# A change to a kernel

A Trainium2 kernel in Tile. Each change is traced through the code before it is run; then its result is given, and at the end why.

## The inputs

From the reference program:

~~~python
D_MODEL = 1024
BATCH = 1
SEQ = 256
DEPTH = 1
GRID_W = 64
CTX_LEN = 256
ATTN_WIDTH = 512
N_HEADS = 8
N_KV_HEADS = 2
HEAD_DIM = ATTN_WIDTH // N_HEADS
KV_REP = N_HEADS // N_KV_HEADS
KV_WIDTH = N_KV_HEADS * HEAD_DIM
CONV_WIDTH = D_MODEL - ATTN_WIDTH
CONV_HEADS = 8
CONV_K = 3
MIX_WIDTH = ATTN_WIDTH + CONV_WIDTH
IN_COLS = ATTN_WIDTH + 2 * KV_WIDTH + 3 * CONV_WIDTH
ROPE_THETA = 10000.0
ROPE_AXIS_DIM = HEAD_DIM // 2
ROPE_FREQS = ROPE_AXIS_DIM // 2
Q_BLOCK = 128
N_GROUPS = 4
EXPERTS_PER_GROUP = 8
N_EXPERTS = N_GROUPS * EXPERTS_PER_GROUP
TOP_K = 2
D_EXPERT = 768
MOE_BLOCK = 128
N_MOD = 6
EPS = 1e-6
CHUNK = 64
D_FF = 2816
FFN_RES_WEIGHT = 0.5
ADA_SUBLAYERS = 3
ADA_WIDTH = ADA_SUBLAYERS * 3 * D_MODEL
MLA_HEADS = 8
MLA_Q_RANK = 256
MLA_KV_RANK = 128
MLA_NOPE = 64
MLA_ROPE = 32
MLA_V = 64
CA_HEADS = 8
CA_HEAD_DIM = 64
CA_LEFT_CHUNKS = 8
CA_BAND = CA_LEFT_CHUNKS + 1
MAX_REL_DIST = 256
CA_WIDTH = CA_HEADS * CA_HEAD_DIM
NEG_INF = -1e30
def setup_inputs(seed=0):
    out = dict(first_inputs(seed))
    for name, value in second_inputs(seed + 1).items():
        if name != "x":
            out[name + "_2"] = value
    return out
def setup_inputs(seed=0):
    import zlib
    import numpy as np
    out = dict(_drawn_inputs(seed))
    spreads = {}
    factors = {'norm1_g': 4.949,
     'q_norm_g': 8.0,
     'k_norm_g': 8.0,
     'attn_out_g': 6.32,
     'conv_out_g': 8.0,
     'norm2_g': 4.715,
     'final_g': 2.836,
     'mla_q_norm_2': 8.0,
     'mla_kv_norm_2': 2.829,
     'rel_bias_2': 4.384,
     'ffn2_norm_2': 3.848}
    for name, (base, spread) in spreads.items():
        noise = np.random.default_rng([zlib.crc32(name.encode()), seed]).standard_normal(out[name].shape)
        drawn = base * np.exp(spread * noise) if base else spread * noise
        out[name] = __import__('jax').numpy.asarray(drawn.astype(out[name].dtype))
    for name, factor in factors.items():
        out[name] = (out[name] * factor).astype(out[name].dtype)
    return out
~~~

## The kernel

This version passes the check below. Parts that the changes do not touch are left out, as marked.

~~~python
import math
from contextlib import ExitStack
import numpy as np
import concourse.bass as bass
import concourse.tile as tile
from concourse import mybir
from concourse.bass import ds
from concourse._compat import with_exitstack
F32 = mybir.dt.float32
F32R = mybir.dt.float32r
I32 = mybir.dt.int32
AF = mybir.ActivationFunctionType
OP = mybir.AluOpType
AX = mybir.AxisListType
PSUM = bass.MemoryType.PSUM
DRAM = bass.MemoryType.DRAM
P = 128
D = 1024
KD = D // P
T = 256
EPS = 1e-6
NEG = -1e30
THETA = 10000.0
SCRATCH = 1024
_COLS = {}
def _const_table():
    parts = []
    def add(name, a):
        a = np.asarray(a, np.float32)
        _COLS[name] = (sum(p.shape[1] for p in parts), a.shape[1])
        parts.append(a)
# ... lines 32 to 50 left out
    return np.concatenate(parts, axis=1).astype(np.float32), n_keep
CONST, N_KEEP = _const_table()
_VEC = {}
def _layout(inputs):
    parts = []
    def add(name, *vs):
        a = np.concatenate([np.reshape(v, (-1, P)) for v in vs], axis=0).T
        _VEC[name] = (sum(p.shape[1] for p in parts), a.shape[1])
        parts.append(a)
    I = inputs
# ... lines 61 to 79 left out
    wgr = np.concatenate([I["w_group"][0], I["w_router"][0]], axis=1)
    wgr = np.reshape(wgr, (KD, P, 36)).transpose(1, 0, 2)
# ... lines 82 to 89 left out
def tile_kernel(ctx: ExitStack, tc: tile.TileContext, A: dict, out: bass.AP, dbg=None):
    nc = tc.nc
    SB = dict(reuse_waits="tile")
    def dump(name, t):
        if dbg and name in dbg:
            nc.sync.dma_start(dbg[name], t)
    psum = {}
    def cut(**tags):
        if psum:
            psum["stack"].close()
        psum.clear()
        psum["stack"] = ExitStack()
        ctx.push(psum["stack"].__exit__)
        psum["pool"] = psum["stack"].enter_context(
            tc.tile_pool(name="psum_" + "_".join(tags), bufs=1, space=PSUM, **SB))
        psum["tags"] = tags
    def bank(tag, name):
        return psum["pool"].tile([P, 512], F32, tag=tag, bufs=psum["tags"][tag], name=name)
    def acc_bank(name="acc"):
        return bank("acc", name)
    def mm_bank(name="mm"):
        return bank("mm", name)
    def tp_bank(name="tp"):
        return bank("tp", name)
    cut(mm=6, tp=2)
    def split(hi, lo, src, eng=None):
        nc.scalar.copy(hi, src)
        (eng or nc.vector).tensor_tensor(lo, src, hi.bitcast(F32), op=OP.subtract)
    def mm3(o, sh, sl, mh, ml, start, stop):
        nc.tensor.matmul(o, sh, mh, start=start, stop=False)
        nc.tensor.matmul(o, sh, ml, start=False, stop=False)
        nc.tensor.matmul(o, sl, mh, start=False, stop=stop)
    keep = ctx.enter_context(tc.tile_pool(name="keep", bufs=1))
    small = ctx.enter_context(tc.tile_pool(name="small", bufs=2))
    K = keep.tile([P, N_KEEP], F32, name="K")
    nc.scalar.dma_start(K, A["konst"][:, 0:N_KEEP])
    def kc(name):
        o, n = _COLS[name]
        return K[:, o:o + n]
    ident = kc("ident")
    NV = sum(n for _, n in _VEC.values())
    VEC = keep.tile([P, NV], F32, name="VEC")
    nc.sync.dma_start(VEC, A["vec"])
    def gcol(name):
        o, n = _VEC[name]
        return VEC[:, o:o + n]
    eps = keep.tile([P, 1], F32, name="eps")
    nc.vector.memset(eps, EPS)
    ones = keep.tile([P, P], F32, name="ones")
    nc.gpsimd.memset(ones, 1.0)
    S24 = keep.tile([P, 24], F32, name="S24")
    nc.scalar.activation(S24, VEC[:, 0:24], AF.Silu)
    sc1_, sc2_ = S24[:, 0:8], S24[:, 16:24]
    X = keep.tile([P, 2, D], F32, name="X")
    mods = keep.tile([P, 6, KD], F32, name="mods")
    wides = {}
    def open_wide():
        wides["stack"] = ExitStack()
        ctx.push(wides["stack"].__exit__)
        wides["pool"] = wides["stack"].enter_context(tc.tile_pool(name="wide", bufs=1, **SB))
    def wide(shape, tag, name=None):
        return wides["pool"].tile(shape, F32, tag=tag, bufs=dict(tmp=2, dg=4, full=2, sq=4)[tag], name=name or tag)
    def load_part(pool, W, part):
        raws = []
        for q in range(2):
            raw = pool.tile([P, 4, D], F32, tag="raw", name="raw")
            nc.sync.dma_start(raw, W[q * 512:(q + 1) * 512, part * D:(part + 1) * D]
                              .rearrange("(k p) n -> p k n", p=P))
            raws.append(raw)
        return raws
    def gemv(*args):
        for R in gemv_steps(*args):
            pass
        return R
    def gemv_steps(raws, sT, bias=None, R=None):
        ps = mm_bank("gv")
        if R is None:
            R = wide([P, 512], "tmp", "R")
# ... lines 168 to 180 left out
    def all_sums(acc):
        ps = mm_bank("gv")
        R = wide([P, 512], "tmp", "R")
        for j in range(4):
            nc.tensor.matmul(ps[32 * j:32 * j + 32, :256], ones[:, 0:32], acc[:, 256 * j:256 * j + 256],
                             start=True, stop=True, tile_position=(0, 32 * j))
        nc.scalar.copy(R[:, 0:256], ps[:, :256])
        return R
    def gemv_cols(R):
        tp = tp_bank()
        for half in range(2):
            nc.tensor.transpose(tp[:, half * P:(half + 1) * P], R[:, half * P:(half + 1) * P], ident)
        return tp[:, 0:256].rearrange("p (h m) -> p h m", h=2)
    def jh(c):
        return c.rearrange("p (j h) -> p h j", h=2)
    def gemv_mod(R, dst, b, g=None, col=0):
        nc.vector.tensor_tensor(jh(dst), gemv_cols(R)[:, :, col:col + 97:32], jh(b), op=OP.add)
        if g is not None:
            nc.vector.scalar_tensor_tensor(dst, dst, 1.0, g, op0=OP.add, op1=OP.mult)
    def gemv_modp(R, dst, b, g=None):
        R, m = R[:, 0:256], R[:, 256:512]
        qk = lambda a: a.rearrange("p (q k) -> p q k", k=KD)
        nc.vector.tensor_tensor(qk(m), qk(R), ka("dsel")[:, :, None].to_broadcast([P, 32, KD]), op=OP.mult)
        nc.vector.tensor_reduce(dst, m.rearrange("p (q k) -> p k q", k=KD), axis=AX.X, op=OP.add)
        nc.vector.tensor_tensor(dst, dst, b, op=OP.add)
        if g is not None:
            nc.vector.scalar_tensor_tensor(dst, dst, 1.0, g, op0=OP.add, op1=OP.mult)
    def row_sums(*args):
        for k in row_sums_steps(*args):
            pass
    def row_sums_steps(raws, s, acc, brow=None):
        nc.scalar.activation(acc, raws[0][:, 0], AF.Copy, scale=s[:, 0:1])
        if brow is not None:
            r, row = brow
            nc.vector.tensor_tensor(acc[r:r + 1], acc[r:r + 1], row, op=OP.add)
        for k in range(1, KD):
            nc.vector.scalar_tensor_tensor(acc, raws[k // 4][:, k % 4], s[:, k:k + 1], acc, op0=OP.mult, op1=OP.add)
            yield k
    def sum_cols(acc, dst, b, g=None):
        gemv_mod(all_sums(acc), dst, b, g)
    def sum_bcast(acc):
        for n in sum_bcast_steps(acc):
            pass
    def sum_bcast_steps(acc):
        for n in range(2):
            ns = slice(512 * n, 512 * n + 512)
            ps = mm_bank("bc")
            nc.tensor.matmul(ps, ones, acc[:, ns], start=True, stop=True)
            nc.scalar.copy(acc[:, ns], ps)
            yield n
    def keep_warm(n, src, bank=acc_bank):
        ps = bank("warm")
        for i in range(n):
            nc.tensor.matmul(ps[:, 0:src.shape[-1]], ident, src, start=True, stop=True)
    dry = small.tile([P, 1], F32, name="dry", bufs=1)
    junk = small.tile([P, 512], mybir.dt.bfloat16, name="junk", bufs=1)
    def sumsq(dst, src):
        nc.scalar.activation(junk[:, 0:src.shape[-1]], src, AF.Square, accum_out=dst)
    def diag(r):
        dg = wide([P, P], "dg")
        nc.vector.tensor_scalar(dg, ident, r, None, op0=OP.mult)
        return dg
    def row_rstd(x, r=None):
        s2 = small.tile([P, 2], F32, tag="s2", bufs=4, name="s2")
        if r is None:
            r = small.tile([P, 1], F32, tag="rs", bufs=4, name="rs")
        sumsq(s2[:, 0:1], x[:, 0:512])
        nc.vector.tensor_scalar(s2[:, 0:1], s2[:, 0:1], 1.0 / D, EPS, op0=OP.mult, op1=OP.add)
        sumsq(s2[:, 1:2], x[:, 512:1024])
        nc.scalar.activation(r, s2[:, 1:2], AF.Sqrt, bias=s2[:, 0:1], scale=1.0 / D)
        nc.vector.reciprocal(r, r)
        return r
    def scale_split(hi, lo, src, sc, sh, pool_lo=False):
        full = wide([P, T], "full")
        nc.scalar.activation(hi, src, AF.Identity, bias=sh, scale=sc)
        nc.vector.tensor_scalar(full, src, sc, sh, op0=OP.mult, op1=OP.add)
        (nc.gpsimd if pool_lo else nc.vector).tensor_tensor(lo, full, hi.bitcast(F32), op=OP.subtract)
    def norm_banks(*tags):
        return [bank(tag, "xT") for tag in tags]
    def norm_T(banks, x, t, n, s2=None):
        if s2 is not None:
            sumsq(s2[:, t, n:n + 1], x[:, t, 512 * n:512 * n + 512])
        for k in range(4 * n, 4 * n + 4):
            o = (k % 2) * T + t * P
            nc.tensor.transpose(banks[k // 2][:, o:o + P], x[:, t, k * P:(k + 1) * P], ident)
    def rstd(r, s2, t):
        nc.vector.tensor_scalar(s2[:, t, 0:1], s2[:, t, 0:1], 1.0 / D, EPS, op0=OP.mult, op1=OP.add)
        nc.scalar.activation(r, s2[:, t, 1:2], AF.Sqrt, bias=s2[:, t, 0:1], scale=1.0 / D)
    def norm_rows(rb, r, t):
        nc.vector.reciprocal(r, r)
        nc.tensor.matmul(rb[:, t * P:(t + 1) * P], ones, diag(r), start=True, stop=True)
    def norm_out(banks, rb, scol, bcol, hi, lo):
        rbs = wide([P, T], "sq", "rbs")
        nc.scalar.copy(rbs, rb[:, 0:T])
        fulls = []
        for k in range(KD + 1):
# ... lines 277 to 287 left out
    g_keep = ctx.enter_context(tc.tile_pool(name="g_keep", bufs=1, **SB))
    GT2 = g_keep.tile([P, D], F32, name="GT2")
    GS2 = g_keep.tile([P, D], F32, name="GS2")
    SH2 = g_keep.tile([P, D], F32, name="SH2")
    G1 = g_keep.tile([P, D], F32, name="G1")
    R5 = GT2[:, 768:1024]
    gs2p = g_keep.tile([P, KD], F32, name="gs2p")
    sh2p = g_keep.tile([P, KD], F32, name="sh2p")
    rs = g_keep.tile([P, 2], F32, name="rs")
    open_wide()
    st_ak = ExitStack()
    ak = st_ak.enter_context(tc.tile_pool(name="ak", bufs=1, **SB))
    wgr = ak.tile([P, KD, 36], F32, name="wgr")
    Lc = ak.tile([P, 36], F32, name="Lc")
    def ka(name):
        o, n = _COLS[name]
        return KA[:, o - N_KEEP:o - N_KEEP + n]
    GT1 = G1
    hc = [ak.tile([P, KD, T], F32R, name=n) for n in ("hch", "hcl")]
    mhi, mlo = hc
    qs_ = ak.tile([P, 8, T], F32R, name="qs_")
    C = ak.tile([P, 2, D], F32, name="C")
    KA = ak.tile([P, CONST.shape[1] - N_KEEP], F32, name="KA")
    oT = C[:, 0].rearrange("p (i t) -> p i t", i=4)
    cv = C[:, 1].rearrange("p (i t) -> p i t", i=4)
# ... lines 313 to 316 left out
    rq = ak.tile([P, 2, 4, 2], F32, name="rq")
    st_ring = ExitStack()
    ring = st_ring.enter_context(tc.tile_pool(name="ringA", bufs=5, side="right", **SB))
    st_a1 = ExitStack()
    a1 = st_a1.enter_context(tc.tile_pool(name="a1", bufs=1, **SB))
    nc.sync.dma_start(C, A["ctx"][0].rearrange("(t p) d -> p t d", p=P))
    nc.sync.dma_start(X, A["x"][0].rearrange("(t p) d -> p t d", p=P))
    nc.scalar.dma_start(KA, A["konst"][:, N_KEEP:])
    nc.scalar.dma_start(wgr, A["wgr"])
    Wm, Bm = A["w_mod"][0], A["b_mod"]
    Wa, Ba = A["w_ada_2"][0], A["b_ada_2"]
    BR = ak.tile([P, D], F32, name="BR")
    def brow(j):
        return 32 * j, BR[32 * j:32 * j + 1]
    parts = {i: load_part(ring, Wm, i) for i in range(2)}
    nc.scalar.dma_start(BR[0:97:32, :], Bm[0, 2 * D:6 * D].rearrange("(j n) -> j n", j=4))
    sT1, sT2 = (ak.tile([P, KD, 32], F32, name=f"sT{i}") for i in (1, 2))
    nc.vector.tensor_copy(sT2, sc2_[:, :, None].to_broadcast([P, KD, 32]))
    for i in range(2):
        nc.vector.tensor_copy(sT1[:, :, 16 * i:16 * i + 16], S24[:, 8 * i:8 * i + 8, None].to_broadcast([P, 8, 16]))
    big = a1.tile([P, 16, T], F32, name="big")
    xT = big.rearrange("p (k s) t -> p k s t", s=2)
    for s_, src in ((0, C), (1, X)):
        dg = [diag(row_rstd(src[:, t])) for t in range(2)]
        for k in range(0, KD, 2):
            ps = mm_bank("xT")
            for kk in range(2):
                for t in range(2):
                    nc.tensor.matmul(ps[:, kk * T + t * P:kk * T + (t + 1) * P],
                                     src[:, t, (k + kk) * P:(k + kk + 1) * P], dg[t], start=True, stop=True)
            nc.scalar.copy(xT[:, k:k + 2, s_], ps.rearrange("p (k t) -> p k t", k=2))
    cols = a1.tile([P, 2, 2, KD], F32, name="cols")
    for part in range(2):
        R = gemv(parts.pop(part), sT1)
        v = gemv_cols(R)
        keep_warm((28, 14)[part], R[:, 0:P], mm_bank)
        for i in range(2):
            dst = cols[:, part, i]
            nc.vector.tensor_tensor(jh(dst), v[:, :, 16 * i:16 * i + 97:32], jh(gcol(f"b_mod{part}")), op=OP.add)
            if part:
                nc.vector.scalar_tensor_tensor(dst, dst, 1.0, gcol("norm1_g"), op0=OP.add, op1=OP.mult)
    nc.vector.tensor_copy(sT1[:, :, 16:32], sT1[:, :, 0:16])
    Win = A["w_in"][0]
    gates = [big[:, 4 * i:4 * i + 4] for i in range(3)]
    kv_raw = big[:, 12:16].rearrange("p (a b) t -> p a b t", a=2)
    def load_cols(c0, n, W=Win, pool=None):
        raw = (pool or ring).tile([P, KD, n], F32, tag="raw", name="raw")
        nc.sync.dma_start(raw, W[:, c0:c0 + n].rearrange("(k p) n -> p k n", p=P))
        return raw
    def proj_tile(pool, src, h, o, eng=None):
        wh = pool.tile([P, KD, P], F32R, tag="wh", bufs=2, name="wh")
        wl = pool.tile([P, KD, P], F32R, tag="wl", bufs=2, name="wl")
        if len(src.shape) == 4:
            v = lambda w: w.rearrange("p k (two d) -> p k two d", two=2)
        else:
            v = lambda w: w
        split(v(wh), v(wl), src, eng)
        for hh, oo in zip(h, o):
            for k in range(KD):
                mm3(oo, wh[:, k], wl[:, k], hh[0][:, k], hh[1][:, k], k == 0, k == KD - 1)
    def head_stats(tiles, pool):
        ps = mm_bank("hs")
        for i, sq in enumerate(tiles):
            nc.tensor.matmul(ps[32 * i:32 * i + 32, :T], ka("ind"), sq, start=True, stop=True,
                             tile_position=(0, 32 * i))
        return ps
    def head_rinv(ps, n):
        nc.scalar.activation(rinv[0:32 * n], ps[0:32 * n, :T], AF.Sqrt, bias=eps[0:32 * n])
        nc.vector.reciprocal(rinv[0:32 * n], rinv[0:32 * n])
    def head_bcast(i, n):
        ps = mm_bank("hb")
        nc.tensor.matmul(ps[:, :T], ka(f"bsel{i}")[0:32 * n], rinv[0:32 * n], start=True, stop=True)
        return ps[:, :T]
    def square(src, eng=None):
        sq = wide([P, T], "sq")
        if eng is None:
            nc.scalar.activation(sq, src, AF.Square)
        else:
            eng.tensor_tensor(sq, src, src, op=OP.mult)
        return sq
    def rope(dst, src, cos, sin, pool):
        ps = mm_bank("sw")
        nc.tensor.matmul(ps[:, :T], kc("perm"), src, start=True, stop=True)
        t1 = pool.tile([P, T], F32, tag="rp1", bufs=2, name="rp1")
        t2 = pool.tile([P, T], F32, tag="rp2", bufs=2, name="rp2")
        nc.gpsimd.tensor_tensor(t1, src, cos, op=OP.mult)
        nc.vector.tensor_tensor(t2, ps[:, :T], sin, op=OP.mult)
        nc.gpsimd.tensor_tensor(dst, t1, t2, op=OP.add)
    rawkv = load_cols(512, 256)
    raw_q = load_cols(0, 512)
    hx = [a1.tile([P, KD, T], F32R, name=n) for n in ("hxh", "hxl")]
    for i, h in ((1, hc), (0, hx)):
        for k in range(KD):
            scale_split(h[0][:, k], h[1][:, k], xT[:, k, 1 - i], cols[:, 1, i, k:k + 1], cols[:, 0, i, k:k + 1],
                        k % 3 == 2)
    parts[2] = load_part(ring, Wm, 2)
    for s_ in range(2):
        ps = mm_bank("kv")
        proj_tile(a1, rawkv[:, :, s_ * P:(s_ + 1) * P], [hc, hx], [ps[:, 0:T], ps[:, T:2 * T]], nc.gpsimd)
        nc.scalar.copy(kv_raw[:, s_], ps.rearrange("p (a t) -> p a t", a=2))
    raw_g = {1: load_cols(1280, 512)}
    qg = ak.tile([P, 1], F32, name="qg")
    nc.vector.tensor_scalar(qg, gcol("q_norm_g"), 0.125, None, op0=OP.mult)
    sqs = []
    def q_tile(i):
        ps = mm_bank("q")
        proj_tile(a1, raw_q.rearrange("p k (two i d) -> p k i two d", two=2, i=4)[:, :, i], [hx], [ps[:, 0:T]])
        sqs.append(square(ps[:, :T]))
        qn = a1.tile([P, T], F32, tag="qn", bufs=2, name="qn")
        nc.scalar.activation(qn, ps[:, :T], AF.Copy, scale=qg)
        return qn
    def q_stack(i, src):
        for half in range(2):
            nat, oth = slice(64 * half, 64 * half + 64), slice(64 - 64 * half, 128 - 64 * half)
            nc.scalar.copy(qs_[nat, 4 * half + i], src[nat])
            nc.vector.tensor_tensor(qs_[oth, 4 * half + i], src[nat], qs_[nat, 4 * half + i].bitcast(F32),
                                    op=OP.subtract)
    def q_rope(i):
        rope(qns[i], qns[i], ka("cos1"), ka("sin1"), a1)
        q_stack(i, qns[i])
    def k_stack(c, src):
        cs = slice(c * T, (c + 1) * T)
        for half in range(2):
            nat, oth = slice(64 * half, 64 * half + 64), slice(64 - 64 * half, 128 - 64 * half)
            nc.scalar.copy(khh[nat, half, cs], src[nat])
            nc.scalar.copy(khh[oth, half, cs], src[nat])
            nc.vector.tensor_tensor(klz[nat, half, cs], src[nat], khh[nat, half, cs].bitcast(F32), op=OP.subtract)
    for half in range(2):
# ... lines 445 to 447 left out
    ps = head_stats([square(kv_raw[:, 0, a], nc.gpsimd) for a in range(2)], a1)
# ... lines 449 to 452 left out
    kn0 = a1.tile([P, T], F32, tag="kn", bufs=1, name="kn0")
    nc.vector.scalar_tensor_tensor(kn0, kv_raw[:, 0, 0], kg, head_bcast(0, 2), op0=OP.mult, op1=OP.mult)
    k_stack(0, kn0)
    kn = a1.tile([P, T], F32, tag="kn", bufs=1, name="kn")
    nc.vector.scalar_tensor_tensor(kn, kv_raw[:, 0, 1], kg, head_bcast(1, 2), op0=OP.mult, op1=OP.mult)
    qns.append(q_tile(2))
    q_rope(1)
    rope(kn, kn, ka("cos1"), ka("sin1"), a1)
    k_stack(1, kn)
    qns.append(q_tile(3))
    row_sums(parts.pop(2), sc1_, GT1, brow(0))
    q_rope(2)
    tp = tp_bank()
    for src in range(2):
        for t in range(2):
            a = 2 * src + t
            nc.tensor.transpose(tp[:, a * P:(a + 1) * P], kv_raw[:, 1, src, t * P:(t + 1) * P], ident)
    nc.vector.tensor_copy(vtok, tp.rearrange("p (a d) -> p a d", a=4))
    raw_g[2] = load_cols(1792, 512)
    parts[3] = load_part(ring, Wm, 3)
    cw = gcol("conv_w")
    for g in (1, 2, 0):
        raw = raw_g.pop(g)
        for i in range(4):
            if g == 1 and i == 1:
# ... lines 478 to 490 left out
            else:
                nc.scalar.copy(gates[g][:, i], ps[:, :T])
        if g == 1:
            raw_g[0] = load_cols(768, 512)
            R3 = gemv(parts.pop(3), sT1)
            sh2c = ak.tile([P, KD], F32, name="sh2c")
            gemv_mod(R3, sh2c, gcol("b_mod3"))
            gemv_modp(R3, sh2p, gcol("b_mod3p"))
            ps = head_stats(sqs, a1)
            qs = a1.tile([P, T], F32, tag="kn", bufs=1, name="qs")
            nc.vector.tensor_copy(qs, ps[:, :T])
            tp = tp_bank()
            for t in range(2):
                nc.tensor.transpose(tp[:, t * P:(t + 1) * P], qs[:, t * P:(t + 1) * P], ident)
            for t in range(2):
                nc.scalar.activation(rq[:, t], tp[:, t * P:(t + 1) * P].rearrange("p (i m) -> p i m", i=4)[:, :, 0:2],
                                     AF.Sqrt, bias=eps)
            nc.vector.reciprocal(rq, rq)
        elif g == 2:
            parts[4] = load_part(ring, Wm, 4)
    st_a1.close()
    st_ao = ExitStack()
    ao = st_ao.enter_context(tc.tile_pool(name="ao", bufs=1, **SB))
    st_ao2 = ExitStack()
    ao2 = st_ao2.enter_context(tc.tile_pool(name="ao2", bufs=1, **SB))
    wo_raw = [[pool.tile([P, 4, 512], F32, name=f"wo_raw{n}{q}") for q in (1, 0)][::-1] for n, pool in ((0, ao2), (1, ao))]
    Wo = A["w_out"][0]
    def load_wo(q, n):
        ns = slice(n * 512, (n + 1) * 512)
        w = wo_raw[n][q]
        if q:
            nc.sync.dma_start(w, Wo[512:1024, ns].rearrange("(k p) n -> p k n", p=P))
        else:
            for half in range(2):
                nc.sync.dma_start(w[64 * half:64 * half + 64],
                                  Wo[256 * half:256 * half + 256, ns].rearrange("(i p) n -> p i n", p=64))
    load_wo(1, 0)
    parts[5] = load_part(ring, Wm, 5)
    row_sums(parts.pop(4), sc1_, GS2)
    load_wo(1, 1)
    load_wo(0, 0)
    load_wo(0, 1)
    parts[6] = load_part(ring, Wa, 0)
    sh_f1 = mods[:, 0]
    sc_f1 = mods[:, 1]
    sh_mx = mods[:, 2]
    parts[7] = load_part(ring, Wa, 1)
    def merge_heads(*args):
        for i in merge_steps(*args):
            pass
    def merge_steps(src, base, g, sqs):
        head_rinv(head_stats(sqs, ao), 4)
        for i in range(4):
            m = wide([P, T], "full")
            nc.vector.scalar_tensor_tensor(m, src[:, i], gcol(g)[:, i:i + 1], head_bcast(i, 4),
                                           op0=OP.mult, op1=OP.mult)
            split(mhi[:, base + i], mlo[:, base + i], m)
            yield i
    cut(S=3, o=1, tp=2, mm=2)
    st_at = ExitStack()
    at = st_at.enter_context(tc.tile_pool(name="at", bufs=1, **SB))
    sqs, pes, PTs = [], [], []
    def scores(i, t, half):
        S = bank("S", "S")
        q = qs_[:, 4 * half + i, t * P:(t + 1) * P]
        nc.tensor.matmul(S, q, khh[:, half], start=True, stop=False)
        nc.tensor.matmul(S, q, klz[:, half], start=False, stop=True)
        r = rq[:, t, i, half:half + 1]
        nm = small.tile([P, 2], F32, tag="nm", bufs=4, name="nm")
        nc.vector.tensor_reduce(nm[:, 0:1], S, axis=AX.X, op=OP.max, negate=True)
        nc.vector.tensor_tensor(nm[:, 0:1], nm[:, 0:1], r, op=OP.mult)
        pe = at.tile([P, 512], F32, tag="pe", bufs=4, name="pe")
        nc.scalar.activation(pe, S, AF.Exp, bias=nm[:, 0:1], scale=r, accum_out=nm[:, 1:2])
# ... lines 564 to 566 left out
    def turn(i, t, half):
        if t == half == 0:
            PTs[:] = [at.tile([P, 4, T], F32, tag="PT", bufs=4, name="PT") for half in range(2)]
        pe, tb = pes.pop(0), tp_bank("pT")
        for kt in range(4):
            nc.tensor.transpose(tb[:, kt * P:(kt + 1) * P], pe[:, kt * P:(kt + 1) * P], ident)
        nc.scalar.copy(PTs[half][:, :, t * P:(t + 1) * P], tb.rearrange("p (k q) -> p k q", k=4))
        if t == half == 1:
            o = bank("o", "o")
            for kt in range(4):
                for half in range(2):
# ... lines 578 to 580 left out
            sqs.append(square(oT[:, i]))
    oc = _COLS["cos1"][0] - N_KEEP
    ws = KA[:, oc:oc + KD * 36].rearrange("p (k n) -> p k n", k=KD)
    gs2c = ak.tile([P, KD], F32, name="gs2c")
    R7 = wide([P, 512], "tmp", "R")
    cv_sq = [square(cv[:, i], nc.gpsimd) for i in range(4)]
    def meanwhile():
        yield from merge_steps(cv, 4, "conv_out_g", cv_sq)
        yield from sum_bcast_steps(GT1)
        nc.vector.tensor_tensor(ws, wgr, sh2c[:, :, None].to_broadcast([P, KD, 36]), op=OP.mult)
        R4 = all_sums(GS2)
        gemv_mod(R4, gs2c, gcol("b_mod4"), gcol("norm2_g"))
        gemv_modp(R4, gs2p, gcol("b_mod4p"), gcol("norm2_gp"))
        nc.vector.tensor_tensor(wgr, wgr, gs2c[:, :, None].to_broadcast([P, KD, 36]), op=OP.mult)
        yield
        rows = row_sums_steps(parts.pop(6), sc2_, SH2)
        for k in gemv_steps(parts.pop(5), sT1, brow(3), R5):
            if k is not None:
                next(rows, None)
            yield
        ps = mm_bank("lc")
        for k in range(KD):
            nc.tensor.matmul(ps[:, 0:36], ones, ws[:, k], start=(k == 0), stop=(k == KD - 1))
        nc.vector.tensor_copy(Lc, ps[:, 0:36])
        yield from gemv_steps(parts.pop(7), sT2, None, R7)
        gemv_mod(R7, sc_f1, gcol("b_ada1"), gcol("ffn1_norm_2"))
        sum_cols(SH2, sh_f1, gcol("b_ada0"))
    more = meanwhile()
# ... lines 609 to 616 left out
    for a in more:
        pass
    st_ring.close()
    dump("oT", oT)
    merge_heads(oT, 0, "attn_out_g", sqs)
    st_at.close()
    cut(S=2, o=1, tp=2, mm=1, acc=2)
    def add_acc(t, n, acc, gate, scale=1.0, eng=nc.vector):
        ns = slice(n * 512, (n + 1) * 512)
        tmp = wide([P, 512], "tmp")
        nc.vector.scalar_tensor_tensor(tmp, acc, scale, gate[:, ns], op0=OP.mult, op1=OP.mult)
        eng.tensor_tensor(X[:, t, ns], X[:, t, ns], tmp, op=OP.add)
    xT2 = C.rearrange("p a (k t) -> p (a k) t", t=T)
    s2 = small.tile([P, 2, 2], F32, name="s2r", bufs=1)
    Lp = []
    def logits(n):
        if n == 0:
            Lp.extend((mm_bank("Lp"), bank("o", "Lp")))
        for t in range(2):
            sumsq(s2[:, n, t:t + 1], X[:, t, 512 * n:512 * n + 512])
        for t in range(2):
            ps = bank("S", "xT2")
            for kk in range(4):
                k = 4 * n + kk
                nc.tensor.transpose(ps[:, kk * P:(kk + 1) * P], X[:, t, k * P:(k + 1) * P], ident)
            for i, copy in enumerate((nc.scalar.copy, nc.vector.tensor_copy)):
                copy(xT2[:, 4 * n + 2 * i:4 * n + 2 * i + 2, t * P:(t + 1) * P],
                     ps[:, 2 * i * P:2 * i * P + 2 * P].rearrange("p (k t) -> p k t", k=2))
    def logits_mm(n):
        for t in range(2):
            for k in range(4 * n, 4 * n + 4):
                nc.tensor.matmul(Lp[t][:, 0:36], xT2[:, k, t * P:(t + 1) * P], wgr[:, k],
                                 start=(k == 0), stop=(k == KD - 1))
    order = [4, 5, 6, 7, 0, 1, 2, 3]
    for n in range(2):
        ns = slice(n * 512, (n + 1) * 512)
        accs = [acc_bank(f"wo{t}") for t in range(2)]
        ws = []
        for a, k in enumerate(order):
            i = 4 * (a % 2)
            wh, wl = (qs_[:, i + b:i + b + 2].rearrange("p a t -> p (a t)") for b in (0, 2))
            split(wh, wl, wo_raw[n][k // 4][:, k % 4])
            ws.append((a, k, wh, wl))
            if a != 6:
                for t in range(2):
                    ts = slice(t * P, (t + 1) * P)
                    for b, kk, wh, wl in ws:
                        mm3(accs[t], mhi[:, kk, ts], mlo[:, kk, ts], wh, wl, b == 0, b == 7)
                ws = []
            if n == 1 and a == 2:
# ... lines 667 to 670 left out
        for t in range(2):
            add_acc(t, n, accs[t], GT1)
        if n == 0:
            st_ao2.close()
    logits(1)
    V = nc.vector
# ... lines 677 to 680 left out
    L = small.tile([P, 2, 36], F32, name="L", bufs=1)
# ... lines 682 to 688 left out
    ORDER = (4,3,2,5,6,1,0,7,8,9,11,10,13,12)
    epools = [st_e.enter_context(tc.tile_pool(name=f"e{i}", bufs=1, side="right", **SB)) for i in range(len(ORDER))]
# ... lines 691 to 693 left out
    def load_piece():
        e, i = divmod(n_e[0], 6)
        if e < 32:
            W, n = Ws[i // 2]
            n //= 2
            w = epools[ORDER[n_e[0] % len(ORDER)]].tile([P, n, 3072 // n], F32, tag="ew", name="ew")
            n_e[0] += 1
            v = W[e].rearrange("(p k) n -> p k n", p=P)[:, n * (i % 2):n * (i % 2) + n]
            cuts = (0, 2, 3) if e == 31 and i == 5 else (0, n)
            for a, b in zip(cuts, cuts[1:]):
                nc.sync.dma_start(w[:, a:b], v[:, a:b])
            pieces.append(w)
    with tc.manual_schedule(engines={mybir.EngineType.SP}):
        for i in range(len(ORDER)):
            load_piece()
    tabs = ctx.enter_context(tc.tile_pool(name="tabs", bufs=1, **SB))
    B = tabs.tile([P, 8, T], F32, name="B")
    COS = tabs.tile([P, T], F32, name="COS")
    SIN = tabs.tile([P, T], F32, name="SIN")
    m_keep = st_e.enter_context(tc.tile_pool(name="m_keep", bufs=1, **SB))
    slot = m_keep.tile([P, 2, 32], F32, name="slot")
    Wt = m_keep.tile([P, 2, 32], F32, name="Wt")
    iota = m_keep.tile([P, 32], F32, name="iota")
    nc.gpsimd.iota(iota, pattern=[[1, 32]], base=-1000, channel_multiplier=0, allow_small_or_imprecise_dtypes=True)
    nblk = m_keep.tile([P, 1], I32, name="nblk")
    cut(acc=4, mm=3, tp=1)
    me = st_e.enter_context(tc.tile_pool(name="me", bufs=2, **SB))
    flat, n_st = B.rearrange("p h t -> p (h t)"), [0]
    def st(n):
        n_st[0] += 2 * n
        return flat[:, n_st[0] - 2 * n:n_st[0]].rearrange("p (t n) -> p t n", t=2)
    def ge(a):
        return a.rearrange("p t (g e) -> p t g e", g=4)
# ... lines 727 to 752 left out
    rk = mm_bank("rk")
    nc.tensor.matmul(rk[:, 0:32], kc("tri"), A12[:, 0], start=True, stop=True)
    nc.tensor.matmul(rk[:, 32:64], kc("tri"), A12[:, 1], start=True, stop=False)
    nc.tensor.matmul(rk[:, 32:64], ones, A12[:, 0], start=False, stop=True)
    V.scalar_tensor_tensor(slot, A12, -1000.0, rk[:, 0:64].rearrange("p (t e) -> p t e", t=2), op0=OP.mult, op1=OP.add)
    def weights():
# ... lines 759 to 780 left out
    FG = SH2
# ... lines 782 to 784 left out
    def prep(g):
        oh = me.tile([P, 2, 4, 32], F32, name="oh")
        ohr = me.tile([P, 2, 4, 32], F32, name="ohr", bufs=1)
# ... lines 788 to 791 left out
        xg = me.tile([P, KD, P], F32, name="xg", bufs=1)
# ... lines 793 to 802 left out
    def back(g, oh):
        nc.gpsimd.tensor_tensor(oh, oh, Wt[:, :, 4 * g:4 * g + 4, None].to_broadcast([P, 2, 4, 32]), op=OP.mult)
        ws = me.tile([P, T], F32, name="ws")
        tp = tp_bank()
        for t in range(2):
            nc.tensor.transpose(tp[:, t * P:(t + 1) * P], oh[:, t].rearrange("p a s -> p (a s)"), ident)
        nc.vector.tensor_copy(ws, tp[:, :T])
        return ws
    def load_bias():
        rb = A["rel"]
        nc.sync.dma_start(B, bass.AP(tensor=rb.tensor, offset=rb.offset, ap=[[1, P], [512, 8], [1, T]]))
    def turn_bias():
        for h in range(0, 8, 2):
            ps = mm_bank("bw")
            nc.tensor.matmul(ps, kc("anti"), B[:, h:h + 2].rearrange("p h t -> p (h t)"), start=True, stop=True)
            nc.vector.tensor_copy(B[:, h:h + 2], ps.rearrange("p (h t) -> p h t", h=2))
        nc.vector.tensor_tensor(B[:, :, 192:256], B[:, :, 192:256],
                                kc("mask")[:, None, :].to_broadcast([P, 8, 64]), op=OP.add)
    def angles():
        V = nc.vector
# ... lines 823 to 842 left out
    def load_fg():
        nc.sync.dma_start(FG, A["final_g"][None, :].to_broadcast([P, D]))
# ... lines 845 to 848 left out
    for g in range(8):
        xg, oh = nxt
        ya = yas[g % 2]
        for a in range(4):
# ... lines 853 to 855 left out
            work = me.tile([P, 192], F32, name="sg"), *(me.tile([P, 6, 32], F32, name=n) for n in ("h", "hT"))
# ... lines 857 to 880 left out
    r1 = tabs.tile([P, 2], F32, name="r1")
    tail(ctx, tc, nc, A, out, dump, dict(
        X=X, small=small, kc=kc, ident=ident, gcol=gcol, sc2_=sc2_, row_sums=row_sums, sum_cols=sum_cols, sum_bcast=sum_bcast, B=B, COS=COS, SIN=SIN,
        load_part=load_part, ones=ones, row_rstd=row_rstd, norm_T=norm_T, norm_banks=norm_banks, norm_rows=norm_rows, norm_out=norm_out, rstd=rstd, sumsq=sumsq, rope=rope, mm3=mm3, split=split, mm_bank=mm_bank,
        tp_bank=tp_bank, acc_bank=acc_bank, eps=eps, load_cols=load_cols, SB=SB, diag=diag, macc=macc, dry=dry, keep_warm=keep_warm, FG=FG, wide=wide, r1=r1,
        sh_f1=sh_f1, sc_f1=sc_f1, square=square, mods=mods, G1=G1, GT2=GT2, GS2=GS2, SH2=SH2, add_acc=add_acc, cut=cut, bank=bank))
def expert(nc, work, mm_bank, xg, wg, wu, wd, dsts, gain):
# ... lines 888 to 902 left out
        row = wd(b)
# ... lines 904 to 906 left out
    for j in range(4):
        nc.vector.tensor_tensor(dsts[j], y[32 * j:32 * j + 32, 0:256],
                                gain[32 * j:32 * j + 32], op=OP.mult)
def overflow(tc, nc, places, nblk, A, Xp, rs, gs2p, sh2p, slot, Wt, iota, ident, macc, gain, mm_bank, tp_bank):
    Wg, Wu, Wd = A["w_gate"][0], A["w_up"][0], A["w_down"][0]
    w0, w1, B, COS, SIN = places
# ... lines 913 to 943 left out
                def rows(W, w):
                    v = W[ds(e, 1)].rearrange("e (p k) n -> p (e k) n", p=P)
                    def load(k):
                        piece = (w0, w1)[k % 2][:, 0:w]
                        nc.sync.dma_start(piece, v[:, k, :])
                        return piece
                    return load
# ... lines 951 to 956 left out
def tail(ctx, tc, nc, A, out, dump, H):
# ... lines 958 to 962 left out
    mm_bank, tp_bank, acc_bank, load_cols = (H[n] for n in ("mm_bank", "tp_bank", "acc_bank", "load_cols"))
    cut, bank = H["cut"], H["bank"]
    V = nc.vector
    t0 = ctx.enter_context(tc.tile_pool(name="t0", bufs=1, side="right", **SB))
    hh = t0.tile([P, KD, T], F32R, name="hh")
    hl = t0.tile([P, KD, T], F32R, name="hl")
    oA = [t0.tile([P, 4, T], F32R, name=n) for n in ("oAh", "oAl")]
    mods, G1, G2 = H["mods"], H["G1"], H["GT2"]
    ring = ctx.enter_context(tc.tile_pool(name="ringT", bufs=3, side="right", **SB))
    Wa, Ba = A["w_ada_2"][0], A["b_ada_2"]
    sc2_ = H["sc2_"]
    load_part, row_sums, sum_cols, sum_bcast = (H[n] for n in ("load_part", "row_sums", "sum_cols", "sum_bcast"))
    def ada(plan, pool):
        pieces = []
        todo = [(p[1], k) for p in plan for k in range(KD)]
        def load():
            if todo:
                part, k = todo.pop(0)
                piece = pool.tile([P, D], F32, tag="ap", bufs=3, name="ap")
                nc.sync.dma_start(piece, Wa[k * P:(k + 1) * P, part * D:(part + 1) * D])
                pieces.append(piece)
# ... lines 984 to 1003 left out
    def load_up(Wi, c):
        raw = ring.tile([P, KD, 2, 256], F32, tag="raw", name="raw")
        for s in range(2):
            c0 = s * 2816 + c * 256
            nc.sync.dma_start(raw[:, :, s], Wi[:, c0:c0 + 256].rearrange("(k p) n -> p k n", p=P))
        return raw
    def gate_up(w):
        pg = mm_bank("pg")
        for s in range(2):
            for k in range(KD):
                mm3(pg[:, s * T:(s + 1) * T], w[s][0][:, k], w[s][1][:, k], hh[:, k], hl[:, k], k == 0, k == KD - 1)
        return pg
    def ffn(Wi, Wo, gate, plan, rate, then, first=None, pre=None, last=None):
        with tc.tile_pool(name="ffn", bufs=2, side="right", **SB) as fp:
# ... lines 1018 to 1021 left out
            first_of = {n: fp.tile(sh, dt, tag=n, name=n) for n, (sh, dt) in places.items()}
            def ftile(n):
                return first_of.pop(n, None) or fp.tile(places[n][0], places[n][1], tag=n, name=n)
            def load(c, raw=None):
                raw = raw or load_up(Wi, c)
                rd = ftile("rawd")
                nc.sync.dma_start(rd, Wo[c * 256:(c + 1) * 256, :].rearrange("(f p) n -> p f n", p=P))
                raws[c] = raw, rd
            def wtile():
                return ftile("wh"), ftile("wl")
            def split_up(w, c, f, s, eng=None):
                split(w[0][:, :, s], w[1][:, :, s], raws[c][0][:, :, s, f * P:(f + 1) * P], eng)
            ahead_of = {}
            def up_w(c, f):
                if f == 0:
                    load(c)
                wt = ahead_of[c, f] = wtile()
                for s in range(2):
                    split_up(wt, c, f, s)
# ... lines 1041 to 1059 left out
            def down_w(c, f):
                dh, dl = ftile("dh"), ftile("dl")
                split(dh, dl, raws[c][1][:, f])
                return dh, dl
            def down(c, f, gh, gl, dh, dl, t, n):
                ts, ns = slice(t * P, (t + 1) * P), slice(n * 512, (n + 1) * 512)
                mm3(accs[t][n], gh[:, ts], gl[:, ts], dh[:, ns], dl[:, ns],
                    c == 0 and f == 0, c == 10 and f == 1)
# ... lines 1068 to 1080 left out
            def ending():
                ws.extend(down_w(*d) for d in ((10, 0), (10, 1)))
                if last is not None:
                    more.append(last(wtile))
                    next(more[0])
# ... lines 1086 to 1119 left out
    rt = small.tile([P, 2], F32, name="rt", bufs=1)
    s2 = small.tile([P, 2, 2], F32, name="s2t", bufs=1)
    sa = small.tile([P, 2, 2], F32, name="sa", bufs=1)
    CHAIN = {mybir.EngineType.Activation, mybir.EngineType.DVE}
    nb = {}
    def closing():
        for t in range(2):
            V.tensor_scalar(X[:, t], X[:, t], r1[:, t:t + 1], None, op0=OP.mult)
    def ahead(t, n, tags=("mm", "mm", "mm", "tp"), rb="acc"):
        i = nb["i"] = nb.get("i", -1) + 1
        if i == 0:
# ... lines 1131 to 1143 left out
    def mixed(scol, bcol):
        norm_out(nb["banks"], nb["rb"], scol, bcol, hh, hl)
    W = A["w_in_2"][0]
# ... lines 1147 to 1174 left out
        def start(t, n):
            ns = slice(n * 512, (n + 1) * 512)
            V.tensor_tensor(X[:, t, ns], macc[t][n], FG[:, ns], op=OP.mult)
            sumsq(sa[:, t, n:n + 1], macc[t][n])
            norm_T(banks, X, t, n)
        def sq_v(t):
            sq = wide([P, 512], "tmp")
            V.scalar_tensor_tensor(sq, X[:, t, 512:1024], 1.0, X[:, t, 512:1024], op0=OP.mult, op1=OP.mult,
                                   accum_out=s2[:, t, 1:2])
        def sums(t):
            a, b = sa[:, t, 0:1], sa[:, t, 1:2]
            V.tensor_tensor(a, a, b, op=OP.add)
            V.tensor_scalar(b, a, EPS / D, EPS * EPS, op0=OP.mult, op1=OP.add)
            V.scalar_tensor_tensor(b, s2[:, t, 1:2], 1.0 / D, b, op0=OP.mult, op1=OP.add)
            nc.scalar.activation(rt[:, t:t + 1], s2[:, t, 0:1], AF.Sqrt, bias=b, scale=1.0 / D)
# ... lines 1190 to 1211 left out
    cut(acc=3, mm=2, po=1, tp=2)
    st_mp = ExitStack()
    mp = st_mp.enter_context(tc.tile_pool(name="mix", bufs=1, **SB))
    oB = [mp.tile([P, 4, T], F32R, name=n) for n in ("oBh", "oBl")]
    cq = mp.tile([P, 4, T], F32, name="cq")
    ck = mp.tile([P, 4, T], F32, name="ck")
    sga = mp.tile([P, KD, T], F32, name="sga")
    vA, vB = (H[n].rearrange("p (t n) -> p t n", t=2) for n in ("GS2", "SH2"))
    def wpair(shape=(KD, P)):
        return [mp.tile([P] + list(shape), F32R, tag=t, bufs=3, name=t) for t in ("wh", "wl")]
    def project(raw, c, dst, M=P):
        for i in range(M // P):
            wh, wl = wpair()
            split(wh, wl, raw[:, :, c + i * P:c + (i + 1) * P])
            for k in range(KD):
                mm3(dst[:, i * T:(i + 1) * T], wh[:, k], wl[:, k], hh[:, k], hl[:, k], k == 0, k == KD - 1)
    def halves(ps):
        return ps.rearrange("p (a t) -> p a t", a=2)
# ... lines 1230 to 1238 left out
        ps = [acc_bank("cv") for t in range(2)]
# ... lines 1240 to 1262 left out
    def fill(n=1):
        for i in range(n):
            next(fills, None)
    st_ml = ExitStack()
    ml = st_ml.enter_context(tc.tile_pool(name="mla", bufs=1, **SB))
    lat = ml.tile([P, 3, T], F32, name="lat")
    kpr = ml.tile([P, T], F32, name="kpr")
# ... lines 1270 to 1273 left out
    raw = ring.tile([P, 2560], F32, tag="raw", name="raw")
# ... lines 1275 to 1280 left out
    lin = ml.tile([P, T], F32, tag="rp1", bufs=2, name="lin")
    rql = ml.tile([P, 2], F32, name="rql")
    kr = kpr
    rope(kr, kpr, COS, SIN, ml)
    ps = mm_bank("lm")
# ... lines 1286 to 1300 left out
    q96 = ml.tile([96, 8, T], F32, name="q96")
    k96 = ml.tile([96, 8, T], F32, name="k96")
    for i in range(2):
        ps = acc_bank("qp")
# ... lines 1305 to 1308 left out
        qp = ml.tile([P, T], F32, tag="qp", bufs=2, name="qp")
# ... lines 1310 to 1315 left out
        ps = acc_bank("qn")
# ... lines 1317 to 1329 left out
        ps = acc_bank("va")
        nc.tensor.matmul(ps, lat[:, 2, t * P:(t + 1) * P], ukv[:, :, 64:128], start=True, stop=True)
        nc.scalar.copy(vA[:, t], ps)
    SEG = ((0, slice(0, P)), (1, slice(P, P + T)))
    def weigh(i, score, bias, scale=None):
        pes = []
        for a in range(2):
            h = 2 * i + a
            S = mm_bank("S")
# ... lines 1339 to 1341 left out
            pe = mp.tile([P, 384], F32, tag="pe", bufs=4, name="pe")
            src = bias(pe, S, h)
            m3 = small.tile([P, 4], F32, tag="m3", bufs=4, name="m3")
# ... lines 1345 to 1357 left out
    def attend(i, pes, v, o):
        PTs = []
        for pe in pes:
# ... lines 1361 to 1363 left out
            PT = mp.tile([P, 384], F32, tag="PT", bufs=2, name="PT")
# ... lines 1365 to 1379 left out
    def bias_a(pe, S, h):
        for c in (64, 320):
            V.tensor_tensor(S[:, c:c + 64], S[:, c:c + 64], mask, op=OP.add)
        return S[:, 0:384]
    def bias_b(pe, S, h):
        V.tensor_tensor(pe[:, 0:P], S[:, 0:P], B[:, h, P:T], op=OP.add)
        V.tensor_tensor(pe[:, P:384], S[:, P:384], B[:, h], op=OP.add)
        return pe
    def score_a(h):
        return q96[:, h], k96[:, h]
    def score_b(h):
        hp = slice(64 * (h % 2), 64 * (h % 2) + 64)
        return cq[hp, h // 2], ck[hp, h // 2]
    def heads(weights, v, o):
        pes = weights(0)
        fill()
        for i in range(1, 4):
            nxt = weights(i)
            attend(i - 1, pes, v, o)
            pes = nxt
            fill()
        attend(3, pes, v, o)
# ... lines 1402 to 1404 left out
    mo = st_mo.enter_context(tc.tile_pool(name="mixo", bufs=1, **SB))
    sg[1] = mo.tile([P, KD, T], F32, name="sgb")
# ... lines 1407 to 1409 left out
    for br, (Wb, o) in enumerate(((A["w_branch_a_2"][0], oA), (A["w_branch_b_2"][0], oB))):
        raw = ring.tile([P, 4, D], F32, tag="raw", name="raw")
# ... lines 1412 to 1426 left out
    for n in range(2):
        raw = ring.tile([P, KD, 512], F32, tag="raw", name="raw")
# ... lines 1429 to 1431 left out
    for n in range(2):
        accs = [acc_bank(f"wo{t}") for t in range(2)]
# ... lines 1434 to 1441 left out
        if n == 1:
            for s in range(2):
                pre[1].append([mo.tile([P, KD, P], F32R, tag=t, bufs=2, name=t) for t in ("ph", "pl")])
# ... lines 1445 to 1453 left out
    cut(acc=4, mm=3, tp=1)
# ... lines 1455 to 1459 left out
    def close(t, n):
        ns = slice(512 * n, 512 * n + 512)
        sumsq(s2[:, t, n:n + 1], X[:, t, ns])
        if t == 1:
            rstd(rt[:, n:n + 1], s2, n)
            if n == 0:
                nc.gpsimd.tensor_tensor(X[:, t, ns], X[:, t, ns], fg[:, ns], op=OP.mult)
        if t + n == 2:
            for i in range(2):
                r = rt[:, i:i + 1]
                V.reciprocal(r, r)
                for m in (1, 0):
                    ms = slice(512 * m, 512 * m + 512)
                    if i == 1 and m == 0:
                        nc.scalar.activation(X[:, i, ms], X[:, i, ms], AF.Copy, scale=r)
                    else:
                        V.scalar_tensor_tensor(X[:, i, ms], X[:, i, ms], r, fg[:, ms], op0=OP.mult, op1=OP.mult)
                    nc.sync.dma_start(out[0, i * P:(i + 1) * P, ms], X[:, i, ms])
# ... lines 1478 to 1480 left out
_INS = ['x', 'ctx', 'w_mod', 'b_mod', 'w_in', 'w_out', 'norm2_g', 'w_gate', 'w_up', 'w_down', 'final_g', 'positions_2',
        'w_ada_2', 'b_ada_2', 'ffn1_w_in_2', 'ffn1_w_out_2', 'w_in_2', 'mla_w_uq_2', 'mla_w_ukv_2',
        'w_branch_a_2', 'w_branch_b_2', 'w_out_2', 'ffn2_w_in_2', 'ffn2_w_out_2', 'final_norm_2']
_OUTS = [((1, 256, 1024), 'float32')]
def kernel(**inputs):
# ... lines 1486 to 1495 left out
    for name, a in named:
        arrays[f"in_{name}_dram"] = a
        args[name] = nc.dram_tensor(f"in_{name}_dram", a.shape, _mybir.dt.from_np(a.dtype),
                                    kind="ExternalInput").ap()
    shape, dtype = _OUTS[0]
    out = nc.dram_tensor("out_0_dram", shape, _mybir.dt.from_np(_np.dtype(dtype)), kind="ExternalOutput").ap()
# ... lines 1502 to 1506 left out
~~~

## The check

Each version is built for the chip and then run in the instruction-level simulator with its race detector on. The run must end, and the outputs must be finite and agree with the reference within bounds. A version can fail by a data race, a semaphore race, a deadlock, NaN or inf, wrong values, a read of memory that it has not written, or a refusal by the build. The simulator fills memory that was never written with NaN and refuses most reads of bytes that still belong to an earlier tile. Tile gives a tile its slot at its first write; tiles of one tag take their slots in the order in which the code first writes them, while other ready work may be reordered; a deadlock over slots is found when the kernel is built.

## Change 1, to the kernel above

~~~diff
--- before.py
+++ after.py
@@ -303,6 +303,7 @@
         o, n = _COLS[name]
         return KA[:, o - N_KEEP:o - N_KEEP + n]
     GT1 = G1
+    R2 = GT1[:, 768:1024]
     hc = [ak.tile([P, KD, T], F32R, name=n) for n in ("hch", "hcl")]
     mhi, mlo = hc
     qs_ = ak.tile([P, 8, T], F32R, name="qs_")
@@ -321,15 +322,12 @@
     a1 = st_a1.enter_context(tc.tile_pool(name="a1", bufs=1, **SB))
     nc.sync.dma_start(C, A["ctx"][0].rearrange("(t p) d -> p t d", p=P))
     nc.sync.dma_start(X, A["x"][0].rearrange("(t p) d -> p t d", p=P))
-    nc.scalar.dma_start(KA, A["konst"][:, N_KEEP:])
-    nc.scalar.dma_start(wgr, A["wgr"])
     Wm, Bm = A["w_mod"][0], A["b_mod"]
     Wa, Ba = A["w_ada_2"][0], A["b_ada_2"]
     BR = ak.tile([P, D], F32, name="BR")
     def brow(j):
         return 32 * j, BR[32 * j:32 * j + 1]
     parts = {i: load_part(ring, Wm, i) for i in range(2)}
-    nc.scalar.dma_start(BR[0:97:32, :], Bm[0, 2 * D:6 * D].rearrange("(j n) -> j n", j=4))
     sT1, sT2 = (ak.tile([P, KD, 32], F32, name=f"sT{i}") for i in (1, 2))
     nc.vector.tensor_copy(sT2, sc2_[:, :, None].to_broadcast([P, KD, 32]))
     for i in range(2):
@@ -404,6 +402,9 @@
         nc.gpsimd.tensor_tensor(dst, t1, t2, op=OP.add)
     rawkv = load_cols(512, 256)
     raw_q = load_cols(0, 512)
+    nc.sync.dma_start(KA, A["konst"][:, N_KEEP:])
+    nc.sync.dma_start(wgr, A["wgr"])
+    nc.sync.dma_start(BR[0:97:32, :], Bm[0, 2 * D:6 * D].rearrange("(j n) -> j n", j=4))
     hx = [a1.tile([P, KD, T], F32R, name=n) for n in ("hxh", "hxl")]
     for i, h in ((1, hc), (0, hx)):
         for k in range(KD):
@@ -456,11 +457,11 @@
     kn = a1.tile([P, T], F32, tag="kn", bufs=1, name="kn")
     nc.vector.scalar_tensor_tensor(kn, kv_raw[:, 0, 1], kg, head_bcast(1, 2), op0=OP.mult, op1=OP.mult)
     qns.append(q_tile(2))
+    gemv(parts.pop(2), sT1, brow(0), R2)
     q_rope(1)
     rope(kn, kn, ka("cos1"), ka("sin1"), a1)
     k_stack(1, kn)
     qns.append(q_tile(3))
-    row_sums(parts.pop(2), sc1_, GT1, brow(0))
     q_rope(2)
     tp = tp_bank()
     for src in range(2):
@@ -586,7 +587,13 @@
     cv_sq = [square(cv[:, i], nc.gpsimd) for i in range(4)]
     def meanwhile():
         yield from merge_steps(cv, 4, "conv_out_g", cv_sq)
-        yield from sum_bcast_steps(GT1)
+        for n in range(2):
+            ps = mm_bank("g1")
+            for i in range(2):
+                j = 2 * n + i
+                nc.tensor.matmul(ps[:, 256 * i:256 * i + 256], ka(f"bsel{j}"), R2, start=True, stop=True)
+            nc.scalar.copy(GT1[:, 512 * n:512 * n + 512], ps)
+            yield
         nc.vector.tensor_tensor(ws, wgr, sh2c[:, :, None].to_broadcast([P, KD, 36]), op=OP.mult)
         R4 = all_sums(GS2)
         gemv_mod(R4, gs2c, gcol("b_mod4"), gcol("norm2_g"))
@@ -620,7 +627,6 @@
     dump("oT", oT)
     merge_heads(oT, 0, "attn_out_g", sqs)
     st_at.close()
-    cut(S=2, o=1, tp=2, mm=1, acc=2)
     def add_acc(t, n, acc, gate, scale=1.0, eng=nc.vector):
         ns = slice(n * 512, (n + 1) * 512)
         tmp = wide([P, 512], "tmp")
@@ -635,7 +641,7 @@
         for t in range(2):
             sumsq(s2[:, n, t:t + 1], X[:, t, 512 * n:512 * n + 512])
         for t in range(2):
-            ps = bank("S", "xT2")
+            ps = tp_bank("xT2")
             for kk in range(4):
                 k = 4 * n + kk
                 nc.tensor.transpose(ps[:, kk * P:(kk + 1) * P], X[:, t, k * P:(k + 1) * P], ident)
@@ -650,7 +656,7 @@
     order = [4, 5, 6, 7, 0, 1, 2, 3]
     for n in range(2):
         ns = slice(n * 512, (n + 1) * 512)
-        accs = [acc_bank(f"wo{t}") for t in range(2)]
+        accs = [bank("S", f"wo{t}") for t in range(2)]
         ws = []
         for a, k in enumerate(order):
             i = 4 * (a % 2)
~~~

### Trace

1. The hunks, in order.
- a. New view `R2 = GT1[:, 768:1024]`, [128, 256] fp32 inside tile `G1` (pool `g_keep`).
- b. The ScalarE-queue loads of `KA`, `wgr` and `BR` are removed.
- c. The same three loads reappear on `nc.sync` after `raw_q = load_cols(0, 512)`.
- d. `row_sums(parts.pop(2), sc1_, GT1, brow(0))` becomes `gemv(parts.pop(2), sT1, brow(0), R2)`, a few lines earlier; it takes one `mm` bank.
- e. `sum_bcast_steps(GT1)` becomes two trips of two `bsel{j}` matmuls on `R2` into an `mm` bank, then a ScalarE copy into `GT1`.
- f. `cut(S=2, o=1, tp=2, mm=1, acc=2)` is removed, so `cut(S=3, o=1, tp=2, mm=2)` stays in force.
- g. `logits` transposes go to tag `tp` instead of `S`.
- h. `accs` come from tag `S` instead of `acc`.

2. Hunks b and c. Does anything read `KA`, `wgr` or `BR` before the new position? Between the two positions stand `diag`/`row_rstd` (using `ident` from `K`), `gemv(parts.pop(part), sT1)` with `bias=None`, and `keep_warm`. None calls `ka` or `brow` in printed lines. The first printed `ka` reads executed are in `rope` and `head_stats`, called after the loads. `BR` is now first read by the gemv of hunk d, also later. The transfers are fp32 to fp32 with no cast, which the Trainium skill's "DMA: Bandwidth & Descriptors" assigns to SP or ACT alike. Program order has each write before its reads, and Tile draws the waits from that.

3. Can the moved loads stick behind a blocked `ring` load? `ring` has 5 slots of tag `raw`. Parts 0 and 1 take four, `rawkv` the fifth, and `raw_q` waits for part 0's first tile. That tile is released by the part-0 gemv, which precedes the `KA` load in program order and so reads nothing from `KA`. The wait ends, and no cycle forms.

4. Hunk d, operands. Lines 168 to 180 of `gemv_steps` are left out. The call has the same argument kinds as `gemv_steps(parts.pop(5), sT1, brow(3), R5)`, with `R5 = GT2[:, 768:1024]`. The printed consumers fix the layout: `gemv_cols` reads `R[:, 0:256]`, and `gemv_mod` accepts either a gemv result or an `all_sums` result. `all_sums` puts columns 256j to 256j+255 on partitions 32j to 32j+31. So a 256-wide `R2` holds quarter j of the 1024-vector on quadrant j. Is `sT1` right? `nc.vector.tensor_copy(sT1[:, :, 16:32], sT1[:, :, 0:16])` precedes the call, so all 32 columns hold `S24[:, 0:8]`, which is `sc1_`, the scale the old `row_sums` used. `brow(0)` is partition 0 of `BR`, holding `Bm[0, 2*D:3*D]`, the bias of part 2, as before.

5. Hunk d, order and slots. `parts[2]` is loaded before the `kv` projections, so the pop finds it. The gemv releases its two `raw` tiles earlier than `row_sums` did, which only eases the ring. Under `cut(mm=6, tp=2)` the printed `q_tile` bank is consumed inside `q_tile` and `head_bcast` banks are consumed by their own line, so a free `mm` slot exists. The gemv is now the first writer of `G1`. Columns 0 to 767 stay unwritten until hunk e, and no printed line reads them before `add_acc`.

6. Hunk e, the aliasing. Is `R2` overwritten before it is read?
- n=0: matmuls j=0, 1 read `GT1[:, 768:1024]`; the copy writes `GT1[:, 0:512]`, disjoint from `R2`.
- n=1: matmuls j=2, 3 read `GT1[:, 768:1024]`; the copy writes `GT1[:, 512:1024]`, which covers `R2`.
That last copy reads `ps`, which both matmuls write, so it runs after them. The j=0, 1 reads are earlier reads of the same tile, which Tile orders before the write. Nothing reads `R2` afterwards, and all 1024 columns of `GT1` are written before `add_acc`.

7. Hunk e, PSUM. Each matmul is `start=True, stop=True`, 256 columns, two per bank. The Trainium skill's "PSUM — Partial Sum Buffer" states that `first_mm` clears written-bits over the bank but not data. The second matmul therefore leaves columns 0 to 255 intact, and nothing accumulates. Both use the full 128-row contraction, so no two row tiles share the bank. The copy reads all 512 columns, all written. The removed block used one `mm` bank per trip and a `yield` per trip; the new one does the same, so the step count of `meanwhile` is unchanged. Neighbouring ScalarE work (`Exp`, the `PT` copies) targets `S` and `tp` banks, which are other tiles.

8. Hunk e, values. Does `bsel{j}` select one row of quadrant j, or two? `_const_table` is left out. `head_bcast` uses `ka(f"bsel{i}")[0:32 * n]` with n=4 and i up to 3, so all four names exist at 128 rows. A tile holds two heads of 64 partitions (`HEAD_DIM` 64). The `rq` lines take columns `0:2` of each 32-group as the two heads, so `head_stats` leaves head 0 on row 32i and head 1 on row 32i+1. `merge_steps` multiplies directly by `head_bcast(i, 4)`, so `bsel{i}` acts as a unit selector of a row of quadrant i per output partition, plausibly 32i for one half and 32i+1 for the other. The gate is right only if those rows of `R2` are equal, bias included. The matmul part is equal by step 4. Where the bias enters is in the unseen lines; `gemv_modp` treats all partitions of a quadrant as holding data, and `bias` is the (row, AP) pair. The printed lines show no mismatch, but this is not fully closed.

9. Hunks f, g and h. Banks total 3+1+2+2 = 8. Does any `acc` use remain? The printed ones were `accs` only; `bank("acc")` would now fail on `psum["tags"]`. Lines 667 to 670, 677 to 680 and 682 to 688 are left out; the printed helpers `logits` and `logits_mm` use `mm`, `o` and `tp`. Slot run:
- n=0: `wo0`, `wo1` take two `S` slots, released earlier by the `Exp` in `scores`.
- n=1: `wo0` takes the third; `wo1` waits for n=0's `add_acc`, which depends on nothing in n=1.
- `logits(0)`: `Lp` holds one `mm` of two and the `o` bank, whose last attention tile is consumed before `merge_heads`.
- `xT2`: two `tp` banks for t=0, 1, each freed by its two copies before `logits(1)` needs them.
The waits dropped with the `cut` become same-tag slot waits within the pool. The ScalarE and VectorE copies from one `ps` are the same tensor, which Tile serializes per bank.

10. Weighing. No fault follows from printed lines. The open risks, in order of meeting: a hidden `acc` use refused at build, then wrong values if the bias misses the rows `bsel{j}` selects. The riskiest new access is the n=1 copy over `R2`, closed by `nc.scalar.copy(GT1[:, 512 * n:512 * n + 512], ps)` depending on the bank both matmuls write. The version is expected to pass.

Verdict before the run: it passes the check (chance of passing: 77 in 100).

### Result

The version passed the check.

## Why change 1 passed

A near version failed with a data race:

~~~text
PsumBankConflict: PSUM bank conflict (core 0): PE WRITE(g1_1359) and the earlier PE WRITE(g1_1359) both use PSUM bank 4, partitions 0-31, and nothing orders them: the earlier instruction is PE instruction #740 and engine PE is only synchronized with PE instructions through #727. PSUM collision: two Tensor Engine matmuls from different row tiles (stationary operands at SBUF partitions 0 and 32, tiling mode 32x128) write the same PSUM bank quadrant (partitions 0-127 and 0-127) without ordering. The PE array runs different row tiles of one tiling mode concurrently; on trn2 this is NRT error 1004 (PSUM_COLLISION) at 4 or more fp32 columns per matmul and silently wrong sums at 1-2 columns.
[cut]
~~~

From that version to this one:

~~~diff
--- before.py
+++ after.py
@@ -458,9 +458,9 @@
     nc.vector.scalar_tensor_tensor(kn, kv_raw[:, 0, 1], kg, head_bcast(1, 2), op0=OP.mult, op1=OP.mult)
     qns.append(q_tile(2))
+    gemv(parts.pop(2), sT1, brow(0), R2)
     q_rope(1)
     rope(kn, kn, ka("cos1"), ka("sin1"), a1)
     k_stack(1, kn)
     qns.append(q_tile(3))
-    gemv(parts.pop(2), sT1, brow(0), R2)
     q_rope(2)
     tp = tp_bank()
@@ -592,6 +592,5 @@
             for i in range(2):
                 j = 2 * n + i
-                nc.tensor.matmul(ps[:, 256 * i:256 * i + 256], ka(f"bsel{j}")[32 * j:32 * j + 32],
-                                 R2[32 * j:32 * j + 32], start=True, stop=True, tile_position=(32 * j, 0))
+                nc.tensor.matmul(ps[:, 256 * i:256 * i + 256], ka(f"bsel{j}"), R2, start=True, stop=True)
             nc.scalar.copy(GT1[:, 512 * n:512 * n + 512], ps)
             yield
~~~

The exposed place is the new broadcast in `meanwhile`, where two matmuls write one `mm` bank, `ps[:, 256 * i:256 * i + 256]` for i = 0, 1. The line that keeps it right is `nc.tensor.matmul(ps[:, 256 * i:256 * i + 256], ka(f"bsel{j}"), R2, start=True, stop=True)`. Its operands carry no partition slice and no `tile_position`, so both matmuls use the same rows of the array.

The near version sliced both operands to `[32 * j:32 * j + 32]` with `tile_position=(32 * j, 0)`. On trip n=0, j=0 and j=1 then have stationary operands at partitions 0 and 32, the pair the message names for `g1_1359` in bank 4, tiling mode 32x128. The diff's other hunk only moves `gemv(parts.pop(2), sT1, brow(0), R2)` a few lines earlier and changes neither operand slices nor the bank sharing of these two matmuls.

The rule comes from the message and from the Trainium skill's "PSUM — Partial Sum Buffer", which agree: different row tiles of one tiling mode must not write one bank quadrant unsynchronised, even at disjoint columns, and 4 or more fp32 columns per matmul raise error 1004. These write 256. Neither version was run on a chip here.

The other hazard, the n=1 copy onto `GT1[:, 512:1024]` covering `R2`, is ordered because it reads the `ps` that the j=2, 3 matmuls write.

The trace in hindsight. The forecast was right. Step 7 decided it: "Both use the full 128-row contraction, so no two row tiles share the bank", the property the near version lacked. 

Steps 4, 8 and 9 rested on left-out lines: `gemv_steps`, `_const_table`, and the blocks around `logits`. The pass settles their doubts in the simulator: the rows that `bsel{j}` selects from `R2` give the gate within bounds, bias included, and no hidden `acc` use remains under `cut(S=3, o=1, tp=2, mm=2)`, whose 8 banks recount correctly.

To carry over. When a change puts several matmuls into one PSUM bank, check the start partition of each stationary operand and its `tile_position`. Disjoint columns do not make different row tiles of one tiling mode safe in one bank quadrant; operands spanning the same rows do.
